# A change to a kernel

A Trainium2 kernel in raw Bass. Each change is traced through the code before it is run; then its result is given, and at the end why.

## The inputs

From the reference program:

~~~python
D_MODEL = 1024
BATCH = 1
SEQ = 512
DEPTH = 2
EPS = 1e-6
GRID_W = 64
POOL_WINDOWS = (2, 4, 8, 16)
N_POOL_GROUPS = 4
POOL_GROUP_DIM = D_MODEL // 8
POOL_DIM = N_POOL_GROUPS * POOL_GROUP_DIM
ATT_HEADS = 8
ATT_KV_HEADS = 2
ATT_HEAD_DIM = D_MODEL // 16
ATT_Q_DIM = ATT_HEADS * ATT_HEAD_DIM
ATT_KV_DIM = ATT_KV_HEADS * ATT_HEAD_DIM
Q_BLOCK = 128
ROPE_THETA = 10000.0
EVEN_IN_DIM = POOL_DIM + ATT_Q_DIM + 2 * ATT_KV_DIM
EVEN_MIX_DIM = POOL_DIM + ATT_Q_DIM
MLSTM_HEADS = 8
MLSTM_QK_DIM = D_MODEL // 16
MLSTM_V_DIM = D_MODEL // 8
MLSTM_QK_WIDTH = MLSTM_HEADS * MLSTM_QK_DIM
MLSTM_V_WIDTH = MLSTM_HEADS * MLSTM_V_DIM
N_GATES = 4 * MLSTM_HEADS
ODD_IN_DIM = 2 * MLSTM_QK_WIDTH + 2 * MLSTM_V_WIDTH + N_GATES
CONV_K = 5
CHUNK = 128
FFN_HIDDEN = -(-8 * D_MODEL // (3 * 256)) * 256
DEPTH_2 = 1
CHUNK_2 = 64
N_MEM = 256
MEM_HEADS = 4
MEM_HEAD_DIM = D_MODEL // MEM_HEADS
MIX_WIDTH = D_MODEL
HG_WIDTH = MIX_WIDTH // 2
HG_HEADS = 4
SB_HEADS = 8
SB_BLOCK = 128
def setup_inputs(seed=0):
    out = dict(first_inputs(seed))
    for name, value in second_inputs(seed + 1).items():
        if name != "x":
            out[name + "_2"] = value
    return out
def setup_inputs(seed=0):
    import zlib
    import numpy as np
    out = dict(_drawn_inputs(seed))
    spreads = {}
    factors = {'ev_b_pool': 4.911,
     'ev_q_gain': 8.0,
     'ev_k_gain': 8.0,
     'od_conv_b': 8.0,
     'ffn1_norm_2': 8.0,
     'mix_norm_2': 4.08,
     'hg_gnorm_2': 8.0,
     'sb_gnorm_2': 45.242,
     'mem_q_norm_2': 8.0,
     'mem_kv_norm_2': 8.0,
     'ffn2_norm_2': 25.141}
    for name, (base, spread) in spreads.items():
        noise = np.random.default_rng([zlib.crc32(name.encode()), seed]).standard_normal(out[name].shape)
        drawn = base * np.exp(spread * noise) if base else spread * noise
        out[name] = __import__('jax').numpy.asarray(drawn.astype(out[name].dtype))
    for name, factor in factors.items():
        out[name] = (out[name] * factor).astype(out[name].dtype)
    return out
~~~

## The kernel

This version passes the check below. Parts that the changes do not touch are left out, as marked.

~~~python
from contextlib import ExitStack, contextmanager
import numpy as np
import concourse.bass as bass
from concourse import mybir
ALU = mybir.AluOpType
ACT = mybir.ActivationFunctionType
AX = mybir.AxisListType
F32 = mybir.dt.float32
F32R = mybir.dt.float32r
I32 = mybir.dt.int32
P = 128
D = 1024
S = 512
KC = D // P
TB = S // P
FF = 2816
FB = FF // P
N_MEM = 256
MB = N_MEM // P
UNIT = 2048
EPS = 1e-6
BIG = 1.0e30
ADA_UNITS = 2 * 3 * KC
ADA_ORDER = (0, 1, 2, 5, 3, 4)
FFN_UNITS = FB + FB // 2
# ... lines 26 to 54 left out
LEVELS = 7
# ... lines 56 to 67 left out
def program(nc, xT, memT, stream, params, tables, even_tables, mix_tables, w_pool, outT):
    ctx = ExitStack()
    with ctx:
# ... lines 71 to 77 left out
        h_hi = place("h_hi", [P, KC, S], F32R)
        h_lo = place("h_lo", [P, KC, S], F32R)
# ... lines 80 to 93 left out
        def area(start, *shape):
            n = int(np.prod(shape))
            assert start + n <= WORK, (start, shape)
            v = work[:, start:start + n]
            if len(shape) == 2:
                v = v.rearrange("p (a b) -> p a b", a=shape[0])
            if len(shape) == 3:
                v = v.rearrange("p (a b c) -> p a b c", a=shape[0], b=shape[1])
            return v
# ... lines 103 to 106 left out
        bank = ctx.enter_context(nc.psum_tensor("bank", [P, 8, 512], F32))
# ... lines 108 to 124 left out
        mix_loaded = sem("mix_loaded")
        mem_loaded = sem("mem_loaded")
# ... lines 127 to 132 stand in the diff
        unit_used = sem("unit_used")
        x_ready = sem("x_ready")
        stored = sem("stored")
        def slot(m):
            return m % 2
        def place_of(m):
            return ADA_UNITS + m
        def split_hi(act, m, i=0):
            act.wait_ge(landed[slot(m)], 16 * (m // 2 + 1) + 16 * i)
            if m >= 2:
                act.wait_ge(unit_used, m - 1 + 2 * i)
            nc.scalar.activation(w_hi[:, slot(m), :], raw[:, slot(m), :], ACT.Copy).then_inc(hi_split, 1)
        def split_lo(dve, m, i=0):
            dve.wait_ge(hi_split, m + 1 + 2 * i)
            nc.vector.tensor_tensor(w_lo[:, slot(m), :], raw[:, slot(m), :], w_hi[:, slot(m), :],
                                    ALU.subtract).then_inc(lo_split, 1)
# ... lines 149 to 154 left out
        def three_passes(out, stationary, moving, first, last):
            nc.tensor.matmul(out, stationary[0], moving[0], start=first, stop=False)
            nc.tensor.matmul(out, stationary[0], moving[1], start=False, stop=False)
            return nc.tensor.matmul(out, stationary[1], moving[0], start=False, stop=last)
        def unit_cols(m):
            return [w[:, slot(m), :].rearrange("p (k n) -> p k n", k=KC) for w in (w_hi, w_lo)]
        def features(pe, m, block, out, wait_chunk=None, src=None, i=0):
            hh, hl = src or (h_hi, h_lo)
            wh, wl = unit_cols(m)
# ... lines 164 to 170 left out
        def both_features(pe, m, out, wait_chunk, wait_high=None):
            wh, wl = unit_cols(m)
# ... lines 173 to 187 left out
        def tokens(pe, m, out, blocks=TB, c0=0, n=256, src=None):
            hh, hl = src or (h_hi, h_lo)
            wh, wl = unit_cols(m)
# ... lines 191 to 196 left out
        def two_banks(m, blocks=TB, n=256):
            b = 2 * slot(m)
            return bank[:, b:b + 2, :].rearrange("p a n -> p (a n)")[:, 0:blocks * n].rearrange(
                "p (t n) -> p t n", t=blocks)
        class Conditioning:
            silu_done = sem("cond_silu")
# ... lines 203 to 215 stand in the diff
            def scalar(self, act, st):
                act.wait_ge(par_loaded, 16)
                nc.scalar.activation(cond[:, :], par[:, PCOL["c"]:PCOL["c"] + KC], ACT.Silu).then_inc(self.silu_done, 1)
                for k in range(KC):
                    self.norm.square(act, k)
                self.norm.take_root(act)
# ... lines 222 to 231 stand in the diff
                    dve.wait_ge(ada_used, n)
                    ins = nc.vector.scalar_tensor_tensor(acc, rows, cond[:, k:k + 1], acc, ALU.mult, ALU.add)
                ins.then_inc(ada_used, 1)
            def sum_rows(self, pe, a):
                q = ADA_ORDER[a]
                pe.wait_ge(ada_used, KC * (a + 1))
                for b in range(16):
                    last = nc.tensor.matmul(bank[:, self.banks[a], 16 * q + b:16 * q + b + 1],
                                            self.acc[a][:, b * P:b * P + P], ones[:, 0:1], start=True, stop=True)
                last.then_inc(self.summed, 1)
            def write_mod(self, dve, st, a):
                q = ADA_ORDER[a]
                dve.wait_ge(self.summed, a + 1)
                c = slice(16 * q, 16 * q + 16)
                st.link(nc.vector.tensor_tensor(mod[:, c], bank[:, self.banks[a], c],
                                                par[:, PCOL["ada_b"] + 16 * q:PCOL["ada_b"] + 16 * q + 16], ALU.add))
                nc.vector.tensor_scalar(mod1[:, c], mod[:, c], 1.0, None, ALU.add).then_inc(self.mod_done, 1)
                dve.wait_ge(self.mod_done, a + 1)
            def vector(self, dve, st):
                dve.wait_ge(par_loaded, 16)
# ... lines 252 to 266 stand in the diff
                self.first, self.each = first, each
# ... lines 268 to 277 stand in the diff
        sq_added = sem("sq_added")
        ms_done = sem("ms_done")
# ... lines 280 to 285 left out
        class Norm:
# ... lines 287 to 302 left out
            def wait_chunk(self, eng, k):
                eng.wait_ge(h_ready, KC * self.n + k + 1)
# ... lines 305 to 321 left out
            def take_inverse(self, dve):
                dve.wait_ge(root_done, self.n + 1)
                nc.vector.reciprocal(self.inv, self.root).then_inc(inv_done, 1)
            def scale_chunk(self, dve, k):
# ... lines 326 to 328 left out
                nc.vector.scalar_tensor_tensor(self.t[:, k, :], x[:, k, :], self.scale(k), bank[:, self.ROW, :],
                                               ALU.mult, ALU.mult).then_inc(scaled, 1)
# ... lines 331 to 358 left out
            ada_first, ada_then, begun = None, None, False
# ... lines 360 to 388 left out
            def stay_busy(self, pe, n, width=S):
                for _ in range(n):
                    nc.tensor.matmul(bank[:, 5, 0:width], ident, tab[:, 0:width], start=True, stop=True)
            def tensor(self, pe):
# ... lines 393 to 404 left out
                elif not self.final:
                    self.stay_busy(pe, 1)
        class Project:
            def __init__(self, name, gate, wait_chunk, during=None):
                self.during = during
                self.m0, self.gate, self.wait_chunk = FIRST_UNIT[name], gate, wait_chunk
# ... lines 411 to 416 stand in the diff
                        self.during.prepare_scalar(act, u)
                    if u < 3:
                        split_next_hi(act, self.m0 + u)
                    for b in range(2):
                        self.after.square(act, 2 * u + b)
                if self.after.late is None:
                    split_next_hi(act, self.last_unit)
            def vector(self, dve, st):
                for u in range(4):
                    m = self.m0 + u
                    if self.during:
                        self.during.prepare_vector(dve, st, u)
                    if u:
                        for k in range(max(1, 2 * u - 2), 2 * u):
                            self.after.add_square(dve, k)
# ... lines 432 to 438 stand in the diff
                self.after.add_square(dve, KC - 2)
                if self.after.late is None:
                    self.after.add_square(dve, KC - 1)
                    split_next_lo(dve, self.last_unit)
# ... lines 443 to 452 stand in the diff
                            last = features(pe, m, b, bank[:, 2 * slot(m) + b, :])
# ... lines 454 to 462 left out
        class FeedForward:
# ... lines 464 to 474 left out
            def scalar(self, act, st):
                def block(r, i):
# ... lines 477 to 480 left out
                    nc.scalar.activation(g_hi[:, bass.ds(2 * i + r, 1), :], self.gu[:, r:r + 1, :],
                                         ACT.Copy).then_inc(g_hi_done, 1)
# ... lines 483 to 496 left out
            def vector(self, dve, st):
                def block(r, i):
                    m, b = self.m0 + r, 2 * slot(self.m0 + r)
                    dve.wait_ge(silu_done, self.j0 + r + 1 + 2 * i)
                    nc.vector.tensor_tensor(self.gu[:, r, :], self.silu[:, r, :], bank[:, b + 1, :],
                                            ALU.mult).then_inc(gated, 1)
# ... lines 503 to 527 left out
                for o in range(KC):
# ... lines 529 to 532 left out
                    nc.vector.scalar_tensor_tensor(x[:, o, :], bank[:, o, :], self.gate(o), x[:, o, :],
                                                   ALU.mult, ALU.add).then_inc(x_ready, 1)
                    if o >= 2:
                        self.after.add_square(dve, o - 1)
            def tensor(self, pe):
                def block(r, i, first=False):
                    m = self.m0 + r
                    pe.wait_ge(lo_split, m + 1 + 2 * i)
# ... lines 541 to 562 left out
                def rows(d, i, first=False, end=False):
                    m = self.md + d
                    wh, wl = (w[:, slot(m), :].rearrange("p (k n) -> p k n", k=2) for w in (w_hi, w_lo))
# ... lines 566 to 568 left out
                    if first:
                        banks = (4, 5, 6, 7, early, early + 1, late, late + 1)
# ... lines 571 to 595 left out
        class ToFeatures:
            def __init__(self, name, rows, first, n, group=None, junk=None, gate=None, gain=None, banks=(4, 5),
# ... lines 598 to 609 left out
                count = TB * self.groups
# ... lines 611 to 691 left out
            def wait_chunk(self, pe, k):
                b = k - self.first
                if 0 <= b < self.n:
                    pe.wait_ge(self.lo, b + 1)
                    if b + 2 < self.n:
                        self.turn(pe, b + 2)
        class Softmax:
# ... lines 699 to 707 left out
            def tensor(self, pe):
                self.ready(pe)
                for s in range(self.n + 3):
                    if s < self.n:
                        if s >= 2:
                            pe.wait_ge(self.p_done, s - 1)
# ... lines 714 to 719 left out
                    if 0 <= t < self.n:
                        pe.wait_ge(self.p_done, t + 1)
# ... lines 722 to 739 left out
            def vector(self, dve, st):
                for s in range(self.n + 2):
                    if s < self.n:
# ... lines 743 to 745 left out
                        nc.vector.tensor_scalar(self.nm[:, s:s + 1], self.mx[:, s:s + 1], -self.scale, None,
                                                ALU.mult).then_inc(self.max_done, 1)
                    t = s - 2
                    if t >= 0:
                        dve.wait_ge(self.p_done, t + 1)
                        nc.vector.reciprocal(self.rc[:, t:t + 1], self.rs[:, t:t + 1]).then_inc(self.inverted, 1)
                    if s < self.n and self.beside:
                        self.beside.vector_step(dve, st, s)
            def scalar(self, act, st):
                for s in range(self.n + 4):
                    if s < self.n:
# ... lines 757 to 759 left out
                        nc.scalar.activation(self.p[:, s % 4, :], bank[:, 4 + s % 2, 0:self.keys], ACT.Exp,
                                             bias=self.nm[:, s:s + 1], scale=self.scale,
                                             accum_out=self.rs[:, s:s + 1]).then_inc(self.p_done, 1)
# ... lines 763 to 765 left out
                    if 0 <= t < self.n:
# ... lines 767 to 769 left out
                        nc.scalar.activation(self.pt[:, t % 2, :], bank[:, 6 + t % 2, 0:self.keys],
                                             ACT.Copy).then_inc(self.pt_done, 1)
                    t = s - 4
                    if t >= 0:
                        act.wait_ge(self.summed, t + 1)
                        act.wait_ge(self.inverted, t + 1)
                        nc.scalar.activation(self.out(t), bank[:, t % 2, 0:self.n_out], ACT.Copy,
                                             scale=self.rc[:, t:t + 1]).then_inc(self.out_done, 1)
        class Even:
            PAD = 8
            W = S + 2 * PAD
            STEPS = 4 * TB
# ... lines 782 to 786 left out
            counts, cos_sin, wp = area(11360, 4, S), area(13408, 2 * S), area(14432, 4, P)
            cos, sin = cos_sin[:, 0:S], cos_sin[:, S:2 * S]
# ... lines 789 to 794 stand in the diff
            def __init__(self, norm):
                self.norm, self.m0 = norm, FIRST_UNIT["even_in"]
# ... lines 797 to 801 left out
                self.q_gained, self.q_squared, self.q_summed, self.q_rooted = (
                    sem("q_" + n) for n in ("gained", "squared", "summed", "rooted"))
                self.swapped, self.roped = sem("qk_swapped"), sem("qk_roped")
                self.u_done, self.u_copied = sem("u_done"), sem("u_copied")
# ... lines 806 to 812 stand in the diff
                else:
                    eng.wait_ge(self.lo, k - 3)
            def gpsimd(self, pool):
                st = Steps(pool, sem("pool_steps"))
                pool.wait_ge(unit_used, self.m0 + 1)
                st.add(nc.gpsimd.memset(self.u[:, :, 0:self.PAD], 0.0))
# ... lines 819 to 825 stand in the diff
                    src, n = self.u[:, g, :], self.W
                    for a in range(g + 1):
# ... lines 828 to 838 left out
            def scalar(self, act, st):
# ... lines 840 to 842 left out
                nc.scalar.activation(self.qn[:, 4, :], bank[:, 0, :], ACT.Copy).then_inc(self.kv_read, 1)
                nc.scalar.activation(self.v_rows, bank[:, 1, :], ACT.Copy).then_inc(self.kv_read, 1)
# ... lines 845 to 849 left out
                nc.scalar.activation(self.v.rearrange("p t n -> p (t n)"), bank[:, 5, :], ACT.Copy).then_inc(
                    self.v_ready, 1)
                for u in (1, 2):
# ... lines 853 to 861 left out
                    for r in range(2):
                        nc.scalar.activation(self.qn[:, 2 * u - 2 + r, :], bank[:, 2 * slot(m + u) + r, :], ACT.Copy,
                                             scale=col("q_gain")).then_inc(self.q_gained, 1)
                    split_next_hi(act, m + u)
                act.wait_ge(self.q_summed, 4)
                nc.scalar.activation(self.q_root, bank[:, 5, 0:32], ACT.Sqrt, bias=eps, scale=1.0 / 64).then_inc(
# ... lines 868 to 875 stand in the diff
                        nc.scalar.activation(h_hi[:, 4 + c, :], bank[:, 0, :], ACT.Copy).then_inc(self.hi, 1)
                    if s < self.STEPS:
# ... lines 878 to 880 left out
                        for h in range(2):
                            c = 2 * s + h
                            nc.scalar.activation(self.p[s % 4][:, h, :], bank[:, 4 + 2 * (s % 2) + h, :], ACT.Exp,
                                                 bias=self.nm[:, c:c + 1], scale=self.q_scale[:, c:c + 1],
                                                 accum_out=self.rs[:, c:c + 1]).then_inc(self.p_done, 1)
                    t = s - 2
                    if 0 <= t < self.STEPS:
# ... lines 888 to 890 left out
                        nc.scalar.activation(self.pt[t % 3].rearrange("p h k n -> p h (k n)"), bank[:, 2:4, :],
                                             ACT.Copy).then_inc(self.pt_done, 1)
                    if s - 3 in self.POOL_STEP:
# ... lines 894 to 907 stand in the diff
                split_next_lo(dve, m)
                conditioning.add_unit(dve, KC + 1)
                dve.wait_ge(self.k_rooted, 1)
                nc.vector.reciprocal(self.k_inv, self.k_root).then_inc(self.k_normed, 1)
                conditioning.add_unit(dve, KC + 2)
                dve.wait_ge(self.k_spread, 1)
                dve.wait_ge(self.kv_read, 2)
# ... lines 915 to 930 stand in the diff
                for s in range(self.STEPS + 6):
                    if s < self.STEPS:
                        c = slice(2 * s, 2 * s + 2)
# ... lines 934 to 936 left out
                        nc.vector.scalar_tensor_tensor(self.nm[:, c], self.mx[:, c], -1.0, self.q_scale[:, c], ALU.mult,
                                                       ALU.mult).then_inc(self.max_done, 1)
                    c = (s - 7) // TB
                    if s >= 7 and (s - 7) % TB == 0 and c < 4:
                        dve.wait_ge(self.hi, c + 1)
                        nc.vector.tensor_tensor(h_lo[:, 4 + c, :], bank[:, 0, :], h_hi[:, 4 + c, :],
                                                ALU.subtract).then_inc(self.lo, 1)
                    t = s - 1
# ... lines 945 to 954 stand in the diff
                        g = self.POOL_STEP.index(s - 1)
                        dve.wait_ge(self.pool_mm, g + 1)
                        nc.vector.tensor_scalar(self.pooled[:, g, :], bank[:, 1, :], col("b_pool", g),
                                                col("pool_scale", g), ALU.add, ALU.mult).then_inc(self.pool_out, 1)
                    if s - 4 in self.POOL_STEP:
                        g = self.POOL_STEP.index(s - 4)
# ... lines 961 to 970 stand in the diff
                    dve.wait_ge(self.q_gained, i)
                st.add(nc.vector.tensor_tensor(self.t[:, 0, :], self.qn[:, b, :], self.cos, ALU.mult))
                dve.wait_ge(self.swapped, i + 1)
                st.link(nc.vector.tensor_tensor(self.t[:, 1, :], bank[:, self.SWAP_BANK[i], :], self.sin, ALU.mult))
                nc.vector.tensor_tensor(self.qk[:, b, :], self.t[:, 0, :], self.t[:, 1, :], ALU.add).then_inc(self.roped, 1)
                dve.wait_ge(self.roped, i + 1)
            def swap(self, pe, i):
# ... lines 978 to 980 left out
                else:
                    pe.wait_ge(self.q_gained, i)
                if i == 2:
                    pe.wait_ge(self.roped, 1)
# ... lines 985 to 991 left out
            def half(self, pe, u, r):
                m = self.m0 + u
                if r == 0:
                    pe.wait_ge(lo_split, m + 1)
                    if u == 2:
                        pe.wait_ge(self.kv_read, 3)
                last = features(pe, m, r, bank[:, 2 * slot(m) + r, :])
                if r:
                    last.then_inc(unit_used, 1)
            def pool_piece(self, pe, i):
                g, part = divmod(i, 2)
                m, r = self.m0 + 3 + g // 2, slice(g % 2 * P, g % 2 * P + P)
# ... lines 1004 to 1015 stand in the diff
            def tensor(self, pe):
                m = self.m0
                pe.wait_ge(lo_split, m + 1)
                pe.wait_ge(conditioning.mod_done, 1)
# ... lines 1020 to 1048 left out
                    self.sum_pairs(pe, bank[:, 5, 8 * b:8 * b + 8], self.sq[:, b - 2, :]).then_inc(self.q_summed, 1)
                for i in (3, 4):
# ... lines 1051 to 1056 stand in the diff
                            pe.wait_ge(self.q_rooted, 1)
                            pe.wait_ge(self.roped, 3)
                        if s == 2 * TB:
                            pe.wait_ge(self.roped, 5)
                        if s >= 2:
                            pe.wait_ge(self.p_done, 2 * s - 2)
                        for h in range(2):
                            r = slice(64 * h, 64 * h + 64)
                            last = nc.tensor.matmul(bank[:, p + h, :], self.qk[r, b, t * P:t * P + P], self.qk[r, 4, :],
                                                    start=True, stop=True)
# ... lines 1067 to 1073 stand in the diff
                            pe.wait_ge(self.roped, 5)
                        for h in range(2):
# ... lines 1076 to 1081 left out
                    if s in self.POOL_STEP:
                        g = self.POOL_STEP.index(s)
                        if g == 0:
                            pe.wait_ge(self.u_copied, 4)
                        else:
                            pe.wait_ge(self.pool_out, g)
# ... lines 1088 to 1100 stand in the diff
                        for k in range(TB):
                            for h in range(2):
                                r = slice(64 * h, 64 * h + 64)
# ... lines 1104 to 1106 left out
        class Mlstm:
            R, H, PAD = 40, 8, 4
# ... lines 1109 to 1133 left out
            def wait_chunk(self, eng, k):
                self.tail.wait_chunk(eng, k)
            def scalar(self, act, st):
                R = self.R
                for u in range(13):
                    m, b = self.m0 + u, 2 * slot(self.m0 + u)
                    act.wait_ge(unit_used, m + 1)
                    if u == 0:
                        nc.scalar.activation(self.gates, bank[:, b, :], ACT.Copy).then_inc(self.s_evac, 1)
                    elif u < 5:
                        nc.scalar.activation(self.raw_qk[:, 2 * u - 2:2 * u, 2:2 + S], bank[:, b:b + 2, :],
                                             ACT.Copy).then_inc(self.s_evac, 1)
# ... lines 1146 to 1201 left out
            def vector(self, dve, st):
                R = self.R
# ... lines 1204 to 1296 left out
            def divide(self, dve, st, q):
# ... lines 1298 to 1300 left out
                dn, ab, fl, rc = (small[:, 12 * 4 + 4 * a:12 * 4 + 4 * a + 4] for a in range(4))
# ... lines 1302 to 1320 left out
            def tensor(self, pe):
                R = self.R
# ... lines 1323 to 1389 left out
        class Hgrn:
            H = 4
            STEPS = LEVELS + 2
# ... lines 1393 to 1395 left out
            v, gate = area(8192, TB, H * P), area(10240, TB, H * P)
# ... lines 1397 to 1603 left out
            def quarter(self, m, j, as_features):
                wh, wl = unit_cols(m)
# ... lines 1606 to 1657 left out
        class Stick:
            H = 8
# ... lines 1660 to 1676 left out
            def wait_chunk(self, pe, k):
                self.hg.tail.wait_chunk(pe, k)
                if k in (2, 3):
                    self.tail.turn(pe, k - 2)
                self.tail.wait_chunk(pe, k)
# ... lines 1682 to 1814 left out
        class Memory:
# ... lines 1816 to 1840 left out
            def prepare_scalar(self, act, u):
# ... lines 1842 to 1845 left out
                if u == 1:
# ... lines 1847 to 1849 left out
                    for k in range(KC):
                        act.wait_ge(self.s_scaled, k + 1)
                        nc.scalar.activation(mem_hi[:, k, :], self.t[:, k, :], ACT.Copy).then_inc(self.s_hi, 1)
            def prepare_vector(self, dve, st, u):
                if u == 1:
# ... lines 1855 to 1857 left out
                    for k in range(KC):
                        nc.vector.scalar_tensor_tensor(self.t[:, k, :], self.mt[:, k, :], col("mem_kv_norm", k),
                                                       self.rstd, ALU.mult, ALU.mult).then_inc(self.s_scaled, 1)
# ... lines 1861 to 1871 left out
            def scalar(self, act, st):
                self.norm.take_root(act)
                for u in range(12):
# ... lines 1875 to 1883 left out
                    nc.scalar.activation(dst, src, ACT.Copy).then_inc(self.s_evac, 1)
# ... lines 1885 to 1901 left out
            def tensor(self, pe):
                pe.wait_ge(self.s_lo, KC)
                for u in range(12):
                    m, b = self.m0 + u, 2 * slot(self.m0 + u)
                    pe.wait_ge(lo_split, m + 1)
# ... lines 1907 to 1934 left out
        conditioning = Conditioning()
        stages = [conditioning]
        def add(stage):
            stages.append(stage)
            return stage
        norm = add(Norm(scale_of(0, 1), shift_of(0, 0), OUT))
# ... lines 1941 to 1946 stand in the diff
        norm = add(Norm(scale_of(1, 1), shift_of(1, 0), DOWN, last))
        norm.ada_first, norm.ada_then = 4, 5
        odd = add(Mlstm(norm))
        last = add(Project("odd_out", shift_of(1, 2), odd.wait_chunk))
        norm = add(Norm(scale_of(1, 4), shift_of(1, 3), OUT, last))
        last = add(FeedForward("ffn1", shift_of(1, 5), norm))
        norm = add(Norm(gain_of("ffn1_norm"), constant("zero"), DOWN, last))
        last = add(FeedForward("ffn2", constant("half"), norm))
        mix_tables_free = KC * updates[0]
        norm = add(Norm(gain_of("mix_norm"), constant("zero"), DOWN, last))
        mix = add(Mix(norm))
        memory = Memory()
        last = add(Project("mix_out", constant("one"), mix.wait_chunk, during=memory))
        memory.norm = Norm(gain_of("mem_q_norm"), constant("zero"), OUT, last, late=False)
        add(memory)
        last = add(Project("mem_out", constant("one"), memory.wait_chunk))
        norm = add(Norm(gain_of("ffn2_norm"), constant("zero"), OUT, last))
        last = add(FeedForward("ffn3", constant("half"), norm))
        final = add(Norm(gain_of("final_norm"), constant("zero"), DOWN, last, final=True))
        n_units = N_UNITS
        block = ctx.enter_context(nc.Block())
        def load_ada(eng, n, held=None):
# ... lines 1969 to 1975 stand in the diff
                at = slice(place_of(m), place_of(m) + 1) if i is None else bass.ds(2 * i + place_of(m), 1)
                sp.wait_ge(lo_split, m - 1 if i is None else 2 * i + m - 1) if m >= 2 else None
                sp.dma_start(raw[:, slot(m), :], stream[at, :, :].rearrange("o p n -> p (o n)")).then_inc(
                    landed[slot(m)], 16)
            sp.dma_start(par[:, :], params[:, :]).then_inc(par_loaded, 16)
            load_ada(sp, 0)
            sp.dma_start(x[:, :, :], xT[:, :, :]).then_inc(x_loaded, 16)
            sp.dma_start(tab[:, 0:2 * P], tables[:, 0:2 * P]).then_inc(tab_loaded, 16)
            for n in range(1, 5):
                load_ada(sp, n)
            load_ada(sp, 5, 5)
            load(0)
            load_ada(sp, 6, 5)
            load_ada(sp, 7, 5)
            load(1)
# ... lines 1991 to 1997 stand in the diff
                load(first, i)
                load(first + 1, i)
            if (n_units - first) % 2:
                load(n_units - 1)
            for k in range(KC):
                sp.wait_ge(scaled, KC * final.n + k + 1)
                sp.dma_start(outT[:, k, :], final.t[:, k, :]).then_inc(stored, 16)
            sp.wait_ge(stored, 16 * KC)
        @block.gpsimd
        def _(pool):
            pool.wait_ge(ada_used, 7)
            pool.dma_start(even.counts.rearrange("p a b -> p (a b)"), even_tables[:, 0:4 * S]).then_inc(even_loaded, 16)
            pool.dma_start(even.cos_sin, even_tables[:, 4 * S:6 * S]).then_inc(even_loaded, 16)
            pool.dma_start(even.wp.rearrange("p a b -> p (a b)"), w_pool[:, :]).then_inc(even_loaded, 16)
# ... lines 2012 to 2021 stand in the diff
                load_ada(pool, n, 4)
            pool.wait_ge(ada_used, 24)
            for n in range(24, 26):
                load_ada(pool, n)
            for n in range(26, 32):
                load_ada(pool, n, 2)
# ... lines 2028 to 2060 left out
def build_stream(i):
# ... lines 2062 to 2065 left out
    even = np.concatenate([w[:, 1024:], heads, w[:, 0:512]], axis=1)
# ... lines 2067 to 2102 left out
def build_tables():
# ... lines 2104 to 2122 left out
    even = np.concatenate([np.tile(np.concatenate(counts)[None, :], (P, 1)), np.cos(ang), sign * np.sin(ang)], axis=1)
# ... lines 2124 to 2128 left out
    run = np.tile((np.arange(S) % P != 0)[None, :], (P, 1))
# ... lines 2130 to 2153 left out
~~~

## The check

Each version is built for the chip and then run in the instruction-level simulator with its race detector on. The run must end, and the outputs must be finite and agree with the reference within bounds. A version can fail by a data race, a semaphore race, a deadlock, NaN or inf, wrong values, a read of memory that it has not written, or a refusal by the build. The simulator fills memory that was never written with NaN and refuses most reads of bytes that still belong to an earlier tile. The race detector takes semaphore waits and drains, with what follows from them, as order. Queue order serves between TensorE's matmuls and transposes, except in the row-tile case below; on another engine it does not order a compute instruction's write after an earlier compute instruction's read, whatever the distance. It also counts as data races, when nothing orders them, two engines on one PSUM bank and 32-partition quadrant, reads included; two matmuls from different row tiles of one tiling mode into one bank and quadrant; and two Pool instructions in which different Q7 cores both read or both write the same 16 partitions, the cores being counted from each operand's start partition. A wait on an engine's compute instruction covers its earlier compute instructions. Most reads of SBUF or PSUM bytes last written under another tensor's name are refused, padding included.

## Change 1, to the kernel above

~~~diff
--- before.py
+++ after.py
@@ -127,6 +127,14 @@
         landed = [sem("landed0"), sem("landed1")]
         ring_landed = [sem("ring_landed%d" % r) for r in range(5)]
         pool_landed = [sem("pool_landed%d" % r) for r in range(4)]
+        by_sync = list(range(KC + 1)) + list(range(KC + 4, 2 * KC))
+        by_pool = [n for n in range(ADA_UNITS) if n not in by_sync]
+        def landing_of(n):
+            if n in by_sync:
+                i = by_sync.index(n)
+                return ring_landed[i % 5], i // 5 + 1
+            i = by_pool.index(n)
+            return pool_landed[i % 4], i // 4 + 1
         ada_used = sem("ada_used")
         hi_split = sem("hi_split")
         lo_split = sem("lo_split")
@@ -203,13 +211,13 @@
             summed = sem("ada_summed")
             mod_done = sem("mod_done")
             RING_A = [area(14944 + UNIT * r, UNIT) for r in range(5)]
-            RING_B = [area(a, UNIT) for a in (21600, 2112, 4160, 6208)]
+            RING_B = [area(a, UNIT) for a in (21600, 2112, 4160, 6208)] + [area(16992, UNIT)] * 4
             RING_G = [area(9216, UNIT), area(18432, UNIT)]
             RING_H = [h_plain[:, r, :] for r in range(1, 4)]
             ring = (RING_A, RING_B, RING_A[1:], RING_G, RING_H, RING_H)
             acc = [area(8288, UNIT), area(14944, UNIT), area(14944, UNIT), area(20480, UNIT), h_plain[:, 0, :],
                    area(22528, UNIT)]
-            banks = (0, 7, 7, 4, 1, 4)
+            banks = (0, 4, 7, 4, 1, 4)
             def rows_of(self, n):
                 ring = self.ring[n // KC]
                 return ring[(n - 32) % 3] if n >= 32 else ring[n % KC % len(ring)]
@@ -222,10 +230,8 @@
                 split_hi(act, 0)
             def add_unit(self, dve, n):
                 k, acc, rows = n % KC, self.acc[n // KC], self.rows_of(n)
-                if n <= KC:
-                    dve.wait_ge(ring_landed[n % 5], 16 * (n // 5 + 1))
-                else:
-                    dve.wait_ge(pool_landed[(n - 9) % 4], 16 * ((n - 9) // 4 + 1))
+                landed_on, count = landing_of(n)
+                dve.wait_ge(landed_on, 16 * count)
                 if k == 0:
                     ins = nc.vector.tensor_scalar(acc, rows, cond[:, k:k + 1], None, ALU.mult)
                 else:
@@ -252,15 +258,16 @@
                 dve.wait_ge(self.silu_done, 1)
                 for n in range(KC - 1):
                     self.add_unit(dve, n)
-                self.norm.take_inverse(dve)
+                    if n == KC - 3:
+                        self.norm.take_inverse(dve)
+                self.add_unit(dve, KC - 1)
                 split_lo(dve, 0)
-                self.add_unit(dve, KC - 1)
                 self.write_mod(dve, st, 0)
             def tensor(self, pe):
                 pe.wait_ge(tab_loaded, 16)
                 self.norm.sum_chunks(pe)
                 self.norm.spread_row(pe)
-                self.norm.stay_busy(pe, 8, 2 * P)
+                self.norm.stay_busy(pe, 4, 2 * P)
                 self.sum_rows(pe, 0)
         class AdaBeside:
             def __init__(self, first, each):
@@ -268,10 +275,13 @@
             def prepare_scalar(self, act, u):
                 pass
             def prepare_vector(self, dve, st, u):
+                if u == 0:
+                    conditioning.write_mod(dve, st, 1)
                 for n in range(self.first + self.each * u, self.first + self.each * (u + 1)):
                     conditioning.add_unit(dve, n)
             def prepare_tensor(self, pe, u):
-                pass
+                if u == 0:
+                    conditioning.sum_rows(pe, 1)
         norms = [0]
         updates = [0]
         sq_done = sem("sq_done")
@@ -411,6 +421,22 @@
                 self.base = KC * updates[0]
                 updates[0] += 1
                 self.last_unit, self.after = self.m0 + 3, None
+                self.begun = False
+            def bank_of(self, u):
+                return 6 if u == 0 and self.begun else 2 * slot(self.m0 + u)
+            def first_chunks(self, pe, k0, k1):
+                m = self.m0
+                if k0 == 0:
+                    pe.wait_ge(lo_split, m + 1)
+                b0 = self.bank_of(0)
+                wh, wl = unit_cols(m)
+                for k in range(k0, k1):
+                    self.wait_chunk(pe, k)
+                    for b in range(2):
+                        r = slice(b * P, b * P + P)
+                        last = three_passes(bank[:, b0 + b, :], (wh[:, k, r], wl[:, k, r]), (h_hi[:, k, :], h_lo[:, k, :]),
+                                            k == 0, k == KC - 1)
+                return last
             def scalar(self, act, st):
                 for u in range(4):
                     if self.during:
@@ -432,7 +458,7 @@
                     dve.wait_ge(unit_used, m + 1)
                     for b in range(2):
                         o = 2 * u + b
-                        nc.vector.scalar_tensor_tensor(x[:, o, :], bank[:, 2 * slot(m) + b, :], self.gate(o),
+                        nc.vector.scalar_tensor_tensor(x[:, o, :], bank[:, self.bank_of(u) + b, :], self.gate(o),
                                                        x[:, o, :], ALU.mult, ALU.add).then_inc(x_ready, 1)
                     if u < 3:
                         split_next_lo(dve, m)
@@ -443,10 +469,13 @@
             def tensor(self, pe):
                 for u in range(4):
                     m = self.m0 + u
-                    pe.wait_ge(lo_split, m + 1)
+                    if not (self.begun and u == 0):
+                        pe.wait_ge(lo_split, m + 1)
                     if u >= 2:
                         pe.wait_ge(x_ready, self.base + 2 * (u - 1))
-                    if u == 0:
+                    if u == 0 and self.begun:
+                        last = self.first_chunks(pe, 6, KC)
+                    elif u == 0:
                         last = both_features(pe, m, bank[:, 2 * slot(m):2 * slot(m) + 2, :], self.wait_chunk)
                     else:
                         for b in range(2):
@@ -789,6 +818,7 @@
             qn, sq, t = area(16992, 5, S), area(19552, 2, S), area(20576, 2, S)
             p = [area(a, 2, S) for a in (21600, 22624, 23648, 19552)]
             v_rows = area(24672, S)
+            U_BANK = (1, 0, 1, 1)
             SWAP_BANK = (7, 6, 7, 2, 3)
             mx, nm, rs, rc, q_root, q_inv, q_scale = (small[:, 32 * a:32 * a + 32] for a in range(7))
             k_root, k_inv = small[:, 224:232], small[:, 232:240]
@@ -806,7 +836,7 @@
                 (self.scored, self.max_done, self.p_done, self.normed, self.turned, self.pt_done, self.summed, self.hi,
                  self.lo) = (
                     sem("even_" + n) for n in ("scored", "max", "exp", "normed", "turned", "pt", "summed", "hi", "lo"))
-            POOL_STEP = (8, 9, 10, 12)
+            POOL_STEP = (8, 10, 12, 14)
             def wait_chunk(self, eng, k):
                 if k < 4:
                     eng.wait_ge(self.mix_lo, k + 1)
@@ -819,7 +849,7 @@
                 nc.gpsimd.memset(self.u[:, :, self.PAD + S:], 0.0).then_inc(self.padded, 1)
                 pool.wait_ge(self.padded, 1)
                 st.settle()
-                pool.wait_ge(ada_used, 2 * KC)
+                pool.wait_ge(ada_used, KC + 4)
                 pool.wait_ge(even_loaded, 48)
                 for g in range(4):
                     pool.wait_ge(self.u_copied, g + 1)
@@ -868,8 +898,8 @@
                     self.q_rooted, 1)
                 self.copy_u(act, 0)
                 for s in range(self.STEPS + 4):
-                    if s in (1, 3, 5):
-                        self.copy_u(act, (s + 1) // 2)
+                    if s in (2, 4, 6):
+                        self.copy_u(act, s // 2)
                     c = (s - 7) // TB
                     if s >= 7 and (s - 7) % TB == 0:
                         act.wait_ge(self.summed, TB * (c + 1))
@@ -894,14 +924,15 @@
                         g = self.POOL_STEP.index(s - 3)
                         act.wait_ge(self.pool_out, g + 1)
                         nc.scalar.activation(h_hi[:, g, :], self.pooled[:, g, :], ACT.Copy).then_inc(self.mix_hi, 1)
-                    if s in (14, 16):
-                        split_hi(act, m + 5 + (s - 14) // 2)
+                    if s in (12, 14):
+                        split_hi(act, m + 5 + (s - 12) // 2)
             def copy_u(self, act, g):
                 if g % 2:
                     act.wait_ge(unit_used, self.m0 + 4 + g // 2)
                 else:
                     act.wait_ge(self.u_done, g // 2 + 1)
-                nc.scalar.activation(self.u[:, g, self.PAD:self.PAD + S], bank[:, 1, :], ACT.Copy).then_inc(self.u_copied, 1)
+                nc.scalar.activation(self.u[:, g, self.PAD:self.PAD + S], bank[:, self.U_BANK[g], :],
+                                     ACT.Copy).then_inc(self.u_copied, 1)
             def vector(self, dve, st):
                 m = self.m0
                 conditioning.add_unit(dve, KC)
@@ -915,16 +946,13 @@
                 nc.vector.scalar_tensor_tensor(self.qn[:, 4, :], self.qn[:, 4, :], col("k_gain"), bank[:, 6, :], ALU.mult,
                                                ALU.mult).then_inc(self.k_normed, 1)
                 split_next_lo(dve, m + 1)
-                conditioning.add_unit(dve, KC + 3)
                 dve.wait_ge(even_loaded, 48)
                 dve.wait_ge(self.k_normed, 2)
-                for i in range(3):
-                    self.rope(dve, st, i)
-                for n in (4, 5):
-                    conditioning.add_unit(dve, KC + n)
+                self.rope(dve, st, 0)
+                self.rope(dve, st, 1)
+                conditioning.add_unit(dve, KC + 3)
+                self.rope(dve, st, 2)
                 split_next_lo(dve, m + 2)
-                for n in (6, 7):
-                    conditioning.add_unit(dve, KC + n)
                 dve.wait_ge(self.q_rooted, 1)
                 st.link(nc.vector.reciprocal(self.q_inv, self.q_root))
                 st.link(nc.vector.tensor_scalar(self.q_scale, self.q_inv, 0.125, None, ALU.mult))
@@ -945,10 +973,9 @@
                     if 0 <= t < self.STEPS:
                         dve.wait_ge(self.p_done, 2 * t + 2)
                         st.link(nc.vector.reciprocal(self.rc[:, 2 * t:2 * t + 2], self.rs[:, 2 * t:2 * t + 2]))
-                        for h in range(2):
-                            p = self.p[t % 4][:, h, :]
-                            nc.vector.tensor_scalar(p, p, self.rc[:, 2 * t + h:2 * t + h + 1], None,
-                                                    ALU.mult).then_inc(self.normed, 1)
+                        p = self.p[t % 4]
+                        nc.vector.tensor_tensor(p, p, self.rc[:, 2 * t:2 * t + 2].unsqueeze(2).to_broadcast([P, 2, S]),
+                                                ALU.mult).then_inc(self.normed, 1)
                     if s < 2:
                         self.rope(dve, st, 3 + s)
                     if s - 1 in self.POOL_STEP:
@@ -961,10 +988,10 @@
                         dve.wait_ge(self.mix_hi, g + 1)
                         nc.vector.tensor_tensor(h_lo[:, g, :], self.pooled[:, g, :], h_hi[:, g, :],
                                                 ALU.subtract).then_inc(self.mix_lo, 1)
-                    if s in (15, 17):
-                        split_lo(dve, m + 5 + (s - 15) // 2)
-                    if s == 17:
-                        conditioning.write_mod(dve, st, 1)
+                    if s in (13, 15):
+                        split_lo(dve, m + 5 + (s - 13) // 2)
+                    if s in (10, 12, 17, 18):
+                        conditioning.add_unit(dve, KC + 4 + (10, 12, 17, 18).index(s))
             def rope(self, dve, st, i):
                 b = (4, 0, 1, 2, 3)[i]
                 if i:
@@ -1004,12 +1031,12 @@
                 wh, wl = unit_cols(m)
                 if part == 0:
                     pe.wait_ge(lo_split, m + 1)
-                    if g:
-                        pe.wait_ge(self.u_copied, g)
+                    if g >= 2:
+                        pe.wait_ge(self.u_copied, 2 * g - 3)
                     else:
                         pe.wait_ge(self.q_gained, 4)
                 for k in range(4 * part, 4 * part + 4):
-                    last = three_passes(bank[:, 1, :], (wh[:, k, r], wl[:, k, r]), (h_hi[:, k, :], h_lo[:, k, :]),
+                    last = three_passes(bank[:, self.U_BANK[g], :], (wh[:, k, r], wl[:, k, r]), (h_hi[:, k, :], h_lo[:, k, :]),
                                         k == 0, k == KC - 1)
                 if part:
                     last.then_inc(unit_used if g % 2 else self.u_done, 1)
@@ -1051,6 +1078,11 @@
                     self.swap(pe, i)
                 self.pool_piece(pe, 1)
                 for s in range(self.STEPS + 3):
+                    if s == self.STEPS + 1:
+                        pe.wait_ge(self.p_done, 2 * self.STEPS)
+                        self.after.first_chunks(pe, 0, 3)
+                    if s == self.STEPS + 2:
+                        self.after.first_chunks(pe, 3, 6)
                     if s < self.STEPS:
                         b, t, p = s // TB, s % TB, 4 + 2 * (s % 2)
                         if s == 0:
@@ -1067,7 +1099,7 @@
                         last.then_inc(self.scored, 1)
                     t = s - 2
                     if 0 <= t < self.STEPS:
-                        pe.wait_ge(self.normed, 2 * t + 2)
+                        pe.wait_ge(self.normed, t + 1)
                         if t:
                             pe.wait_ge(self.pt_done, t)
                         else:
@@ -1088,13 +1120,11 @@
                         pe.wait_ge(self.pool_ready, g + 1)
                         nc.tensor.matmul(bank[:, 1, :], self.wp[:, g, :], self.pooled[:, g, :], start=True,
                                          stop=True).then_inc(self.pool_mm, 1)
-                    if s == self.STEPS:
-                        conditioning.sum_rows(pe, 1)
                     t = s - 3
                     if 0 <= t:
                         pe.wait_ge(self.pt_done, t + 1)
                         if t == 0:
-                            pe.wait_ge(self.q_gained, 4)
+                            pe.wait_ge(self.u_copied, 2)
                         elif t % TB == 0:
                             pe.wait_ge(self.lo, t // TB)
                         q = slice(t % TB * P, t % TB * P + P)
@@ -1941,6 +1971,7 @@
         conditioning.norm, norm.begun = norm, True
         even = add(Even(norm))
         last = add(Project("even_out", shift_of(0, 2), even.wait_chunk, during=AdaBeside(2 * KC, 2)))
+        even.after, last.begun = last, True
         norm = add(Norm(scale_of(0, 4), shift_of(0, 3), OUT, last))
         norm.ada_first = 2
         last = add(FeedForward("ffn0", shift_of(0, 5), norm, ada=True))
@@ -1969,7 +2000,7 @@
             if held:
                 eng.wait_ge(ada_used, n + 1 - held)
             eng.dma_start(conditioning.rows_of(n), stream[n:n + 1, :, :].rearrange("o p n -> p (o n)")).then_inc(
-                ring_landed[n % 5] if n <= KC else pool_landed[(n - 9) % 4], 16)
+                landing_of(n)[0], 16)
         @block.sync
         def _(sp):
             def load(m, i=None):
@@ -1991,7 +2022,13 @@
             load_ada(sp, 8, 4)
             sp.dma_start(tab[:, 2 * P:], tables[:, 2 * P:]).then_inc(more_loaded, 16)
             f = FIRST_UNIT["ffn0"]
-            for m in range(2, f + FFN_UNITS):
+            for m in range(2, 7):
+                load(m)
+            sp.wait_ge(even.roped, 5)
+            load_ada(sp, 12)
+            for n in range(13, 16):
+                load_ada(sp, n, 1)
+            for m in range(7, f + FFN_UNITS):
                 load(m)
             first = f + FFN_UNITS
             with sp.Fori(0, (n_units - first) // 2) as i:
@@ -2012,10 +2049,9 @@
             pool.wait_ge(h_ready, KC)
             for n in range(9, 12):
                 load_ada(pool, n)
-            for n in range(12, 16):
-                load_ada(pool, n, 4)
             even.gpsimd(pool)
             pool.wait_ge(even.turned, even.STEPS)
+            pool.wait_ge(ada_used, 2 * KC)
             for n in range(16, 20):
                 load_ada(pool, n)
             for n in range(20, 24):
~~~

### Trace

1. The hunks, in order.
- New `landing_of`: sync gets units 0..8 and 12..15, Pool gets the rest.
- `RING_B` gains four copies of 16992; `banks[1]` goes 7 to 4.
- `take_inverse` moves, `split_lo(0)` follows unit 7, and `stay_busy` shrinks.
- `AdaBeside` takes over `sum_rows(1)` and `write_mod(1)`.
- `Project` gets `bank_of` (banks 6, 7) and `first_chunks`.
- `Even` gets `U_BANK`, new `POOL_STEP`, new `copy_u` and split steps, one `normed` per step, and units 12..15 at s = 10, 12, 17, 18.
- Sync loads 12..15 after `roped` 5. Pool waits for `ada_used` 12 in `gpsimd`, and for 16 before load 16.

2. Landing semaphores. The sync list has 13 entries: n=12 is index 9 (ring 4, count 2), n=13 index 10 (ring 0, count 3), n=14 ring 1 count 3, n=15 ring 2 count 3. Pool: 9, 10, 11, 16 are indices 0..3, each on its own semaphore with count 1; 17 is ring 0 count 2. Can two loads be in flight on one semaphore? n=20 (index 7, ring 3) waits `ada_used` 17, so unit 16 was consumed. n=24 (index 11) follows `ada_used` 24. n=26 (index 13, ring 1) waits 25, beyond unit 22. The Trainium skill's DMA page warns about sharing a semaphore between transfers in flight. Here the earlier one was consumed each time. The gates on 32..47 are left out.

3. SBUF at 16992. One unit covers 16992..19040, which is `qn` blocks 0..3; block 4 begins at 19040. Who still uses those blocks when sync writes? Sync waits `even.roped` 5. The vector ropes blocks 2 and 3 at s=0 and 1, after `swapped` 4 and 5, and before the loop it waited `q_rooted`, which follows the squares and sums. PE, ACT and vector accesses of those blocks are therefore covered. Units 13..15 are held 1: n=13 waits `ada_used` 13, so one slot is refilled only after its read.

4. Pool work at `ada_used` 12. Units 8..11 are at 21600, 2112, 4160 and 6208. The value 12 means unit 11 was read, and units 12..15 no longer lie there. Unit 8 at 21600 overlaps `p[0]`, but is added before any exp. Unit 11 now comes between ropes 1 and 2, also before the loop, hence before pt copies.

5. `acc[1]` and `acc[2]` both start at 14944. Could unit 16 overwrite `acc[1]` before PE reads it? `prepare_vector(0)` calls `write_mod(1)` first, which waits `summed` 2, then adds unit 16. Load 16 itself goes to 16992 (`RING_A[1]`), last used by unit 15, and Pool waits `ada_used` 16. The gate, columns 16..23, is written before the evacuation of unit 0 reads it.

6. Sync order for deadlock. `load(6)` waits `lo_split` 5, unit 4, whose pieces must finish before `copy_u(3)` at ACT s=6. Load 12 then precedes vector s=10. n=13 waits unit 12 (s=10) and is needed at s=12; n=14 waits s=12 and is needed at 17; n=15 waits s=17 and is needed at 18. `load(7)` comes after n=15. Splits at s=13 and 15 need loads 5 and 6, both issued earlier. No cycle.

7. Bank 0 for g=1. PE waits `q_gained` 4 before writing, so ACT has read the last q blocks from banks 0 and 1. `copy_u(1)` at ACT s=2 reads bank 0; PE's attention output at t=0 (s=3) waits `u_copied` 2. For g=2 in bank 1 the wait is 2*2-3 = 1, for g=3 it is 3: each covers the previous copy from bank 1. `pool_mm` in bank 1 starts at s=8 after `u_copied` 4. The exact steps of pieces 2..7 are left out; the waits on data are sound, and `copy_u(2)` at ACT s=4 depends only on g=2, which needs `u_copied` 1.

8. `h_hi[4]` is written at ACT s=7, `copy_u(3)` at s=6 has already waited for `unit_used` of the last piece. PE reads of the old h are covered. The `h_lo` write follows `hi`.

9. `normed`. One broadcast `tensor_tensor` over [P, 2, 512] replaces two; `rc` was linked just before, both inputs start at partition 0 in SBUF, and the zero step is on a source. PE waits t+1: at t=0, 1; at t=15, 16. The vector makes exactly 16. The ACT wait for reuse of `p` is in left-out lines.

10. Pool stage at 8, 10, 12, 14. For g=3: PE s=14 matmul waits `pool_out` 3 (vector s=13); vector s=15 writes `pool_out` 4; ACT s=17 writes `mix_hi` 4; vector s=18 writes `mix_lo` 4. For g=2 `mix_lo` 3 comes at vector s=16. All indices lie within the loops (PE to 18, ACT to 19, vector to 21).

11. `first_chunks`. At PE s=17 it waits `p_done` 32: every exp, hence every max, has read banks 4..7, and the scores from both row tiles have completed. It needs `lo_split` 6 (vector s=13) and `mix_lo` 3 (vector s=16). Neither needs PE s=17: ACT s=15 waits `summed` 12 from PE s=14. At s=18 it needs `mix_lo` 4, which needs ACT s=17, whose pt copy needs transposes issued in PE s=17. The remaining chunks 6 and 7 need `lo` 3 and 4, made at vector s=15 and 19, the latter from PE s=18. No circle.

12. Could another matmul clear the bits of the open groups? The Trainium skill's PSUM page says `first_mm` clears a bank per quadrant. Between the pieces PE writes banks 2, 3 (transposes) and 0 (output). Banks 6 and 7 are separate; b=0 and b=1 have their own bank. Start is at k=0 and stop at k=7 only.

13. Project banks afterwards. m0 is five units after even_in: u=0 uses 6, 7; u=1 uses 0, 1, already read when `lo` 4 and `mix_lo` 4 arrived; u=2 uses 2, 3, last read by pt copies, with `pt_done` 16 waited at s=18. u=3 waits `x_ready` base+4, the evacuation of u=1. `bank_of` gives the vector the same banks. `sum_rows(2)` in bank 7 waits `ada_used` 24, after the vector read banks 6 and 7.

14. Start of the program. `take_inverse` after unit 5 waits on root, which depends on x and table loads queued before any held load. `split_lo(0)` after unit 7 waits for ACT's `split_hi(0)`, which needs `load(0)`, held only by `ada_used` 1. Pool's `ada_used` 7 is still reached. Fewer busy matmuls change no data.

15. Forecast. No fault follows from the printed lines. The riskiest new access is the early accumulation into banks 6 and 7, closed by `pe.wait_ge(self.p_done, 2 * self.STEPS)`; next is the DMA onto `qn`, closed by `sp.wait_ge(even.roped, 5)`. The version is expected to pass, with doubt left for the omitted piece schedule and buffer layout.

Verdict before the run: it passes the check (chance of passing: 80 in 100).

### Result

The version passed the check. It also gave the right result on a Trainium2 chip.

## Why change 1 passed

A near version failed with a data race:

~~~text
RaceCondition: Single-core race (core 0)
WRITE(work_62) without proper synchronization with prior op WRITE(work_62) that updates ring_landed2 to 48, but this WRITE only waited on ring_landed2 >= 32. Both are SDMA packets (numbered per (queue, engine) ring, over the whole run, in the order their producers registered them): prior is packets on HWDGE queue of SP (qSPDynamicHW) engines 0,1,2,3,4,5,6,7,8,9,10,11,12,13,14,15 (#23 on engine 0); current is packets on SWDGE queue 0 (qPoolDynamic) engines 0,1,2,3,4,5,6,7,8,9,10,11,12,13,14,15 (#6 on engine 0): different DMA queues, and nothing but a waited semaphore orders packets across queue [cut]
[cut]
~~~

From that version to this one:

~~~diff
--- before.py
+++ after.py
@@ -218,5 +218,5 @@
             acc = [area(8288, UNIT), area(14944, UNIT), area(14944, UNIT), area(20480, UNIT), h_plain[:, 0, :],
                    area(22528, UNIT)]
-            banks = (0, 7, 7, 4, 1, 4)
+            banks = (0, 4, 7, 4, 1, 4)
             def rows_of(self, n):
                 ring = self.ring[n // KC]
@@ -1080,4 +1080,5 @@
                 for s in range(self.STEPS + 3):
                     if s == self.STEPS + 1:
+                        pe.wait_ge(self.p_done, 2 * self.STEPS)
                         self.after.first_chunks(pe, 0, 3)
                     if s == self.STEPS + 2:
@@ -2051,4 +2052,5 @@
             even.gpsimd(pool)
             pool.wait_ge(even.turned, even.STEPS)
+            pool.wait_ge(ada_used, 2 * KC)
             for n in range(16, 20):
                 load_ada(pool, n)
~~~

The tightest place is the reuse of offset 16992. The new `RING_B` puts units 12 to 15 at `area(16992, UNIT)`, and unit 16 lands on `RING_A[1]`, which is 14944 + 2048 = 16992. Sync issues the load of unit 15, Pool that of unit 16. The DMA skill page says that only a completion semaphore orders such transfers, and the message repeats this.

`pool.wait_ge(even.turned, even.STEPS)` does not supply that order. PE gives the sixteenth `turned` at s=17, while the vector adds unit 15 at s=18. The added `pool.wait_ge(ada_used, 2 * KC)` does: `ada_used` 16 follows the add of unit 15, which waited for its landing and read the slot.

The near version lacks that line. Its message names two writes on `work_62`, the prior one raising `ring_landed2` to 48. By `landing_of`, unit 15 has index 12 of the sync list, so ring 2, count 3, 48. The other write is on the Pool queue and is likely unit 16. It was covered only to 32, which is unit 7. The message is cut and prints no offset, but the count and both queues fit this pair alone.

The trace in hindsight. The forecast was right, and step 5 decided it: "Load 16 itself goes to 16992 (`RING_A[1]`), last used by unit 15, and Pool waits `ada_used` 16". Step 2 had the count that the message shows, unit 15 on ring 2 with count 3. 

Step 15 ranked the accumulation in banks 6 and 7 and the load onto `qn` first, and did not list the reuse by unit 16, where the near version broke. Step 7 rested on left-out lines for the piece schedule, and step 9 left the ACT wait for `p` open. Where `prepare_tensor` is called inside `Project` is left out too. The pass in the simulator and the right result on the chip settle these doubts for this version.

To carry over. When a change points a ring slot of one DMA queue at bytes that another queue loads next, check that the second load waits for a count given after the last load there has landed and been read. A wait on another engine's progress through the same stage may come one step too early.
